# A change to a kernel

A Trainium2 kernel in raw Bass. Each change is traced through the code before it is run; then its result is given, and at the end why.

## The inputs

From the reference program:

~~~python
D_MODEL = 1024
BATCH = 1
SEQ = 1024
DEPTH = 1
DEC_BATCH = 8
DEC_SEQ = 4
PAST_LEN = 8192
PAGE_SIZE = 128
HEAD_DIM = 64
N_HEADS = 8
D_ATTN = N_HEADS * HEAD_DIM
D_CONV = D_MODEL - D_ATTN
CONV_WIDTH = 3
WINDOWS = (128, 512, 2048)
DILATIONS = (1, 4, 16)
MAX_WINDOW = max(WINDOWS)
Q_BLOCK = 128
D_IN = 3 * D_ATTN + 3 * D_CONV
D_FF = -(-8 * D_MODEL // (3 * 256)) * 256
RMS_EPS = 1e-6
ATTN_SCALE = HEAD_DIM ** -0.5
NEG_INF = -1e30
kernel_name = "hymba_longnet_shortconv_step"
_drawn_inputs = setup_inputs
def setup_inputs(seed: int = 0) -> dict:
    key = jax.random.key(seed)
    ks = jax.random.split(key, 16)
    f32 = jnp.float32
    n_buf = min(MAX_WINDOW, PAST_LEN)
    def nrm(k, shape, scale):
        return jax.random.normal(k, shape, f32) * scale
    return {
        'x_prompt': nrm(ks[0], (BATCH, SEQ, D_MODEL), 1.0),
        'x_sample': nrm(ks[1], (DEC_BATCH, DEC_SEQ, D_MODEL), 1.0),
        'state_attn_k': nrm(ks[2], (DEPTH, DEC_BATCH, n_buf, N_HEADS, HEAD_DIM), 1.0),
        'state_attn_v': nrm(ks[3], (DEPTH, DEC_BATCH, n_buf, N_HEADS, HEAD_DIM), 1.0),
        'state_conv': nrm(ks[4], (DEPTH, DEC_BATCH, CONV_WIDTH - 1, D_CONV), 1.0),
        'norm_mix_g': 1.0 + nrm(ks[5], (DEPTH, D_MODEL), 0.01),
        'w_in': nrm(ks[6], (DEPTH, D_MODEL, D_IN), D_MODEL ** -0.5),
        'w_conv': nrm(ks[7], (DEPTH, CONV_WIDTH, D_CONV), CONV_WIDTH ** -0.5),
        'w_out': nrm(ks[8], (DEPTH, D_ATTN + D_CONV, D_MODEL), (D_ATTN + D_CONV) ** -0.5),
        'norm_ffn_g': 1.0 + nrm(ks[9], (DEPTH, D_MODEL), 0.01),
        'w_gate': nrm(ks[10], (DEPTH, D_MODEL, D_FF), D_MODEL ** -0.5),
        'w_up': nrm(ks[11], (DEPTH, D_MODEL, D_FF), D_MODEL ** -0.5),
        'w_down': nrm(ks[12], (DEPTH, D_FF, D_MODEL), D_FF ** -0.5),
        'norm_final_g': 1.0 + nrm(ks[13], (D_MODEL,), 0.01),
    }
def setup_inputs(seed=0):
    import zlib
    import numpy as np
    out = dict(_drawn_inputs(seed))
    spreads = {}
    factors = {'norm_mix_g': 3.827,
     'norm_ffn_g': 39.864,
     'norm_final_g': 30.028,
     'state_attn_k': 2.942,
     'state_attn_v': 3.572}
    for name, (base, spread) in spreads.items():
        noise = np.random.default_rng([zlib.crc32(name.encode()), seed]).standard_normal(out[name].shape)
        drawn = base * np.exp(spread * noise) if base else spread * noise
        out[name] = __import__('jax').numpy.asarray(drawn.astype(out[name].dtype))
    for name, factor in factors.items():
        out[name] = (out[name] * factor).astype(out[name].dtype)
    return out
~~~

## The kernel

This version passes the check below. Parts that the changes do not touch are left out, as marked.

~~~python
from contextlib import ExitStack
import numpy as np
import concourse.bass as bass
from concourse import mybir
F32 = mybir.dt.float32
F32R = mybir.dt.float32r
I32 = mybir.dt.int32
I16 = mybir.dt.int16
ALU = mybir.AluOpType
ACT = mybir.ActivationFunctionType
AX = mybir.AxisListType
P = 128
# ... lines 13 to 15 left out
NB, NT = 8, 4
SAMP = NB * NT
TOK = PROMPT + SAMP
NC = 3
CH = TOK // NC
HEADS, HD = 8, 64
# ... lines 22 to 33 left out
HALF = ROW // 2
# ... lines 35 to 39 left out
RING = 3
# ... lines 41 to 46 left out
def f32(ap):
    return ap.bitcast(F32)
def build(nc, xT, w, gains, taps, conv_state, state_k, state_v, yT, kT, v_out, conv_tail):
    with ExitStack() as ctx:
        def sb(name, shape, dt=F32):
            return ctx.enter_context(nc.sbuf_tensor(name, shape, dt))
        def sem(name):
            return ctx.enter_context(nc.semaphore(name))
        with nc.sbuf_tensor("late", [P, 2, KT, TOK], F32) as late:
            pass
        act_hi = sb("act_hi", [P, KT, TOK], F32R)
        act_lo = sb("act_lo", [P, KT, TOK], F32R)
# ... lines 59 to 68 left out
        s_turn = sb("s_turn", [P, 8, P])
        work = sb("work", [P, 4244])
        age_i = sb("age_i", [P, 1024], I16)
        ident = sb("ident", [P, P])
        ones = sb("ones", [P, P])
# ... lines 74 to 78 left out
        row_neg, row_sum, row_rec = (sb(n, [P, 8]) for n in ("row_neg", "row_sum", "row_rec"))
        k_s = sb("k_s", [P, 4, SAMP])
        v_s = sb("v_s", [SAMP, DA])
        q_blk = sb("q_blk", [P, 4, NB, NT * HEADS])
# ... lines 83 to 88 left out
        head_mask = sb("head_mask", [P, HEADS, HD])
# ... lines 90 to 112 left out
        o_b = resid[:, 0:512]
        stack = [resid[:, 5376:8448], late[:, 1, 4:8, :].rearrange("p k t -> p (k t)")[:, 0:3072]]
        st_q = [s[:, 0:1024] for s in stack]
        st_k = [s[:, 1024:2048] for s in stack]
        st_v = [s[:, 2048:3072].rearrange("p (k e) -> p k e", k=KT) for s in stack]
# ... lines 118 to 123 stand in the diff
            if i == 0:
                return out32[:, :, :].rearrange("p a t -> p (a t)")[:, 1024 + P * h:1024 + P * h + P]
            if i == 1:
                return s_turn[:, 2 * h:2 * h + 2, :].rearrange("p a t -> p (a t)")
            base, room = ((3840, 768), (0, 896), (1792, 1024))[(i - 2) % 3]
            return resid[:, base + room * h:base + room * h + n]
        ps = ctx.enter_context(nc.psum_tensor("ps", [P, 8, 512], F32))
        q_d = nc.dram_tensor("q_d", [4, P, TOK], F32).ap()
        consts_in = sem("consts_in")
        x_in = [sem(f"x_in{k}") for k in range(KT)]
        w_in = [sem(f"w_in{i}") for i in range(STAGE)]
        rows_stored = [sem(f"rows_stored{i}") for i in range(OUT_RING)]
        k_ld, v_ld = [sem("k_ld0"), sem("k_ld1")], [sem("v_ld0"), sem("v_ld1")]
        qk_in, v_in = [sem("qk_in0"), sem("qk_in1")], [sem("v_in0"), sem("v_in1")]
        x2_in = [sem(f"x2_in{k}") for k in range(KT)]
        y_out = sem("y_out")
        made = sem("made")
# ... lines 141 to 147 stand in the diff
        s_scored, s_turned, s_pv, s_chan = sem("s_scored"), sem("s_turned"), sem("s_pv"), sem("s_chan")
        scored, turned, pv_done = sem("scored"), sem("turned"), sem("pv_done")
        sq_done, root, hi_done = sem("sq_done"), sem("root"), sem("hi_done")
        job_copied, h_copied, conv_hi = sem("job_copied"), sem("h_copied"), sem("conv_hi")
        s_exped, s_copied = sem("s_exped"), sem("s_copied")
        exped, act_copied, mix_hi, v_kept = sem("exped"), sem("act_copied"), sem("mix_hi"), sem("v_kept")
        h_sq, silu_done, hid_hi = sem("h_sq"), sem("silu_done"), sem("hid_hi")
        dve_chain = sem("dve_chain")
        mean_sq, y_done, lo_done = sem("mean_sq"), sem("y_done"), sem("lo_done")
        kept, own_put = sem("kept"), sem("own_put")
        c_used, b_used, tail_done = sem("c_used"), sem("b_used"), sem("tail_done")
# ... lines 159 to 165 stand in the diff
        def norm_slot(which, i):
            return sq6[i % 6] if which == 0 else out32[:, 2 + i % 2, :]
        def cols(c):
# ... lines 169 to 174 stand in the diff
        def _(sp):
            def unit(u, slot=None):
                if slot is not None or u >= STAGE:
                    sp.wait_ge(w_split, 2 * (u - STAGE) + 2)
                s = u % STAGE if slot is None else slot
                sp.dma_start(w_stage[:, s, :], w[u]).then_inc(w_in[s], 16)
            unit(0)
            sp.dma_start(g_sb[:, :, :], gains).then_inc(consts_in, 16)
            sp.dma_start(taps_sb[:, :, :], taps).then_inc(consts_in, 16)
            sp.dma_start(cst_sb[:, :, :, :], conv_state).then_inc(consts_in, 16)
            for k in range(KT):
                sp.dma_start(res[:, k, :], xT[:, k, :]).then_inc(x_in[k], 16)
            for u in range(1, 4):
                unit(u)
            def load_keys(m):
                b, hp = divmod(m, 4)
                if m >= 2:
                    sp.wait_ge(s_scored, m - 1)
                sp.dma_start(k_ring[m % 2][:, :, SAMP * (1 - b):SAMP * (1 - b) + KEYS],
                             state_k[hp, :, 4 * b:4 * b + 4, :]).then_inc(k_ld[m % 2], 16)
            def load_values(n):
                b, i = divmod(n, KBLK)
                if n >= 2:
                    sp.wait_ge(s_pv, n - 1)
                sp.dma_start(v_ring[n % 2], state_v[i, :, 4 * b:4 * b + 4, :]).then_inc(v_ld[n % 2], 16)
            for u in range(QK_UNITS):
                for j in range(NC * u, NC * u + NC):
                    n, c = QK_ORDER[j]
                    sp.wait_ge(job_copied, j + 1)
                    sp.dma_start((q_d[n] if n < 4 else kT[n - 4])[:, cols(c)],
                                 out32[:, j % OUT_RING, :]).then_inc(rows_stored[j % OUT_RING], 16)
                unit(u + 4)
                if u in FIRST_KEYS_BEHIND:
                    sp.wait_ge(y_done, NC * KT)
                    load_keys(FIRST_KEYS_BEHIND.index(u))
            for i in range(V_JOBS):
                j, vb, tt = QK_JOBS + i, i // VT, i % VT
                m = P if tt < VT - 1 else SAMP
                sp.wait_ge(job_copied, j + 1)
                sp.dma_start(v_out[tt * P:tt * P + m, 256 * vb:256 * vb + 256],
# ... lines 215 to 219 left out
                if i in SCORES_BEHIND:
                    load_keys(SCORES_BEHIND.index(i) + 2)
            unit(15)
            sp.wait_ge(job_done, QK_JOBS + V_JOBS)
# ... lines 224 to 248 left out
            def load_queries_keys(g):
                sp.dma_start(st_q[g % 2], q_d[g, :, 0:PROMPT]).then_inc(qk_in[g % 2], 16)
                sp.dma_start(st_k[g % 2], kT[g, :, 0:PROMPT]).then_inc(qk_in[g % 2], 16)
            def load_pair_values(g):
                sp.dma_start(st_v[g % 2], v_out[0:PROMPT, P * g:P * g + P].rearrange("(k p) n -> p k n", p=P)
                             ).then_inc(v_in[g % 2], 16)
            for s in range(OUT_RING):
                sp.wait_ge(rows_stored[s], 16 * ROWS_STORED[s])
            sp.wait_ge(s_scored, 8)
            sp.wait_ge(s_biased, 2)
# ... lines 259 to 261 left out
            sp.wait_ge(job_done, IN_JOBS)
            load_queries_keys(1)
            load_pair_values(1)
            for g in (2, 3):
                unit(25 + g)
                sp.wait_ge(scored, KT * (g - 1))
# ... lines 268 to 274 stand in the diff
                unit(u)
            with sp.Fori(0, 10) as it:
                for s in range(6):
                    unit(6 * it + 37 + s, (37 + s) % STAGE)
            unit(97)
            for i in range(NC * KT):
                c, k = divmod(i, KT)
                sp.wait_ge(y_done, 2 * NC * KT + i + 1)
                sp.dma_start(yT[:, k, cols(c)], res[:, k, cols(c)]).then_inc(y_out, 16)
            sp.wait_ge(tail_done, 4)
            sp.dma_start(conv_tail, tail_sb[:, :, :]).then_inc(y_out, 16)
            sp.wait_ge(y_out, 16 * (NC * KT + 1))
        @block.gpsimd
        def _(pool):
            chain = Chain(pool, pool_chain)
            chain(pool.memset(ident[:, :], 0.0))
            pool.memset(ones[:, :], 1.0).then_inc(made, 1)
            chain(pool.affine_select(out=ident[:, :], in_=ident[:, :], compare_op=ALU.not_equal, fill=1.0,
                                     base=0, pattern=[[-1, P]], channel_multiplier=1))
            def split(u, slot, stage, arrived, released, hi=None, lo=None):
                pool.wait_ge(w_in[stage], arrived)
                if released is not None:
                    pool.wait_ge(job_done, released)
                    pool.tensor_tensor(gate_cell[:, 0:1], ones[:, 0:1], ones[:, 0:1], ALU.mult)
# ... lines 299 to 301 left out
                pool.tensor_tensor(lo, w_stage[:, stage, :], f32(hi), ALU.subtract).then_inc(w_split, 1)
# ... lines 303 to 310 left out
            pool.iota(head_i, pattern=[[1, HEADS], [0, HD]], base=0, channel_multiplier=0)
# ... lines 312 to 315 left out
            pool.memset(q_blk[:, :, :, :], 0.0).then_inc(q_zeroed, 1)
            straight(1)
            straight(2)
            for i in range(1, NC * KT, 2):
                c, k = divmod(i, KT)
                pool.wait_ge(hi_done, i + 1)
                pool.tensor_tensor(act_lo[:, k, cols(c)], norm_slot(0, i), f32(act_hi[:, k, cols(c)]),
                                   ALU.subtract).then_inc(pool_lo, 1)
            def conv_low(p):
                pool.wait_ge(conv_hi, p + 1)
                pool.tensor_tensor(pair_lo[:, p, :], acc_c, f32(pair_hi[:, p, :]), ALU.subtract).then_inc(conv_lo, 1)
            for u in range(3, OUT0 + 1):
# ... lines 328 to 347 stand in the diff
                    return
                for i in range(NC * half, NC * half + NC):
                    f, c = divmod(i, NC)
                    pool.wait_ge(hid_hi, 12 * it + 6 * g + i + 1)
                    pool.tensor_tensor(pair_lo[:, 2 * (g % 2) + f, cols(c)], silu[:, f, cols(c)],
                                       f32(pair_hi[:, 2 * (g % 2) + f, cols(c)]), ALU.subtract).then_inc(hid_lo, 1)
            pool.wait_ge(pv_done, STEPS // 2)
# ... lines 355 to 366 left out
            for j, (n, c) in enumerate(LAST_ORDER):
                pool.wait_ge(h_sq, NC * KT + j + 1)
                if n == 0:
                    pool.tensor_copy(ssum[:, cols(c)], sq6[j % 6]).then_inc(last_ss, 1)
                else:
                    pool.wait_ge(last_ss, j)
                    pool.tensor_tensor(ssum[:, cols(c)], ssum[:, cols(c)], sq6[j % 6], ALU.add).then_inc(last_ss, 1)
        @block.tensor
        def _(pe):
# ... lines 376 to 382 left out
            def tile_job(bank, c, slot):
                for k in range(KT):
                    mm = three_pass(ps[:, bank, 0:CH], slot, k, slice(P * k, P * k + P),
                                    act_hi[:, k, cols(c)], act_lo[:, k, cols(c)], k == 0, k == KT - 1)
                mm.then_inc(job_done, 1)
            pe.wait_ge(made, 1)
            for k in range(KT):
                pe.wait_ge(sq_done, k + 1)
                for c in range(NC):
                    mm = pe.matmul(ps[:, c, 0:CH], ones[:, :], sq[k % 2][:, cols(c)], start=(k == 0), stop=(k == KT - 1))
                mm.then_inc(ss_done, 1)
# ... lines 394 to 402 left out
            def sample_scores(m):
# ... lines 404 to 409 left out
                for half in range(2):
                    for j in range(4):
                        mm = pe.matmul(ps[32 * j:32 * j + 32, half, 0:HALF], q_blk[:, hp, 4 * b + j, :],
                                       k_ring[m % 2][:, j, HALF * half:HALF * half + HALF], start=(hp == 0), stop=(hp == 3))
                mm.then_inc(s_scored, 1)
            def sample_turn(b):
                first, own = SAMP * (1 - b), KEYS * b
                pe.wait_ge(s_exped, b + 1)
                for i in range(KBLK):
                    mm = pe.transpose(ps[:, i // 4, P * (i % 4):P * (i % 4) + P],
                                      s_row[:, first + P * i:first + P * i + P], ident[:, :])
                pe.transpose(ps[0:SAMP, 1, 384:512], s_row[:, own:own + SAMP], ident[:, :]).then_inc(s_turned, 1)
            def sample_own_values(b):
# ... lines 423 to 426 left out
                for j in range(4):
                    pe.matmul(ps[32 * j:32 * j + 32, 2, :], s_turn[0:SAMP, 7, 32 * j:32 * j + 32], v_s[:, :],
                              start=True, stop=False)
            def sample_values(n):
                b, i = divmod(n, KBLK)
                pe.wait_ge(v_ld[n % 2], 16 * (n // 2 + 1))
                for j in range(4):
                    mm = pe.matmul(ps[32 * j:32 * j + 32, 2, :], s_turn[:, i, 32 * j:32 * j + 32], v_ring[n % 2][:, j, :],
                                   start=False, stop=(i == KBLK - 1))
                mm.then_inc(s_pv, 1)
            def sample_channels(b):
                pe.wait_ge(s_weighed, b + 1)
                for n in range(4):
                    mm = pe.matmul(ps[:, 2, 16 * n:16 * n + 16], o_b[:, P * n:P * n + P], sel_t[:, :],
                                   start=True, stop=True)
                mm.then_inc(s_chan, 1)
            for i in range(V_JOBS):
                j, vb, tt = QK_JOBS + i, i // VT, i % VT
                m = P if tt < VT - 1 else SAMP
                tk = slice(P * tt, P * tt + m)
# ... lines 447 to 449 left out
                for k in range(KT):
                    u = QK_UNITS + 2 * vb + k // 4
                    hi, lo = (last_hi, last_lo) if u == CONV0 - 1 else (w_hi[:, u % RING], w_lo[:, u % RING])
                    wc = slice(256 * (k % 4), 256 * (k % 4) + 256)
                    out = ps[0:m, IN_BANK + i % 6, 0:256]
                    pe.matmul(out, act_hi[:, k, tk], hi[:, wc], start=(k == 0), stop=False)
                    pe.matmul(out, act_hi[:, k, tk], lo[:, wc], start=False, stop=False)
                    mm = pe.matmul(out, act_lo[:, k, tk], hi[:, wc], start=False, stop=(k == KT - 1))
                mm.then_inc(job_done, 1)
                if i in SCORES_BEHIND:
                    sample_scores(SCORES_BEHIND.index(i))
            def scores(t):
# ... lines 462 to 472 left out
                for half in range(1 if n <= 512 else 2):
                    width = min(n - 512 * half, 512)
                    for h in range(2):
                        r = slice(HD * h, HD * h + HD)
                        mm = pe.matmul(ps[:, 2 * h + half, 0:width], st_q[g % 2][r, P * i:P * i + P],
                                       st_k[g % 2][r, 512 * half:512 * half + width], start=True, stop=True)
                mm.then_inc(scored, 1)
            def turn(t):
                for f in range(fills_through(t - 1), fills_through(t)):
                    h, k0, nk = FILLS[f][1:]
# ... lines 483 to 489 stand in the diff
                    mm.then_inc(turned, 1)
            def values(u, part):
                g, i = u // 4, 2 * (u % 4) + 1
                half = (i + 1) // 2
                if part == 0:
                    pe.wait_ge(v_in[g % 2], 16 * (g // 2 + 1))
                    pe.wait_ge(act_copied, copied_through(2 * u + 1, 0))
# ... lines 497 to 503 stand in the diff
                        r = slice(HD * h, HD * h + HD)
                        mm = pe.matmul(ps[r, 7, qs], st_v[g % 2][:, k, r], p_turn[h][u % 2][:, k, qs],
                                       start=(k == 0), stop=(k == i))
                if part:
                    mm.then_inc(pv_done, 1)
            def out_job(j):
                n, c = OUT_ORDER[j]
                unit_ready(OUT0 + n)
                if j < 2:
                    pe.wait_ge(biased, 2 * STEPS)
# ... lines 514 to 520 stand in the diff
                    if k == 3 and n == 0:
                        pe.wait_ge(mix_lo, STEPS // 2 - 2 + c)
                    mm = three_pass(ps[:, j % 6, 0:CH], (OUT0 + n) % RING, k, slice(P * k, P * k + P),
                                    hi[:, k % 4, cols(c)], lo[:, k % 4, cols(c)], i == 0, i == KT - 1)
                mm.then_inc(job_done, 1)
            def conv_bank_free(cj):
                if cj < 0:
                    pe.wait_ge(job_copied, QK_JOBS + 12 + conv_bank(cj) - IN_BANK + 1)
                    return
                p, r = divmod(cj, 9)
                pe.wait_ge((h_copied, c_used, b_used)[r // NC], NC * p + r % NC + 1)
            for cj in range(CONV_JOBS):
                n, c = divmod(cj, NC)
                if c == 0:
                    unit_ready(CONV0 + n)
                conv_bank_free(cj - CONV_RING)
                tile_job(conv_bank(cj), c, n % RING)
                if cj == 1:
                    sample_turn(0)
                if cj == 3:
                    pe.wait_ge(job_copied, QK_JOBS + V_JOBS)
                    sample_own_values(0)
                if cj in VALUES_BEHIND:
                    sample_values(VALUES_BEHIND.index(cj))
                for m in range(4):
                    if cj == LATE_SCORES_BEHIND[m]:
                        sample_scores(4 + m)
                if cj == 16:
                    sample_channels(0)
                if cj == 17:
                    sample_turn(1)
                if cj == 19:
                    sample_own_values(1)
                if cj in LATE_VALUES_BEHIND:
# ... lines 555 to 563 stand in the diff
            pe.wait_ge(b_used, 12)
            for t in range(2, STEPS):
                scores(t)
                turn(t - 2)
                if t >= 4:
                    values((t - 4) // 2, t % 2)
            pe.wait_ge(conv_lo, 4)
            pe.wait_ge(s_mixed, 2)
            turn(STEPS - 2)
            values(STEPS // 2 - 2, 0)
# ... lines 574 to 579 stand in the diff
            def sum_of_squares(which, c):
                pe.wait_ge((h_ss, last_ss)[which], chunk_end(which, c))
                if which == 0 and c == 2:
                    pe.wait_ge(mean_sq, NC + 1)
                bank = 6 + c % 2 if which == 0 else c
                pe.matmul(ps[:, bank, 0:CH], ones[:, :], ssum[:, cols(c)], start=True, stop=True).then_inc(ss_all, 1)
            for j in range(2, NC * KT):
                out_job(j)
                if j in SUMS_BEHIND:
                    sum_of_squares(0, SUMS_BEHIND.index(j))
            def gate_up(it, g, first=False):
# ... lines 591 to 598 left out
                for n in range(2 if first else 0, 4):
                    u = FFN0 + n if first else FFN0 + 6 * g - 2 + n
                    unit_ready(12 * it + u)
                    for c in range(NC):
                        if n >= 2:
                            i = FIRST_GATES.index((n - 2, c)) if first else 3 * (n - 2) + c
# ... lines 605 to 608 left out
            def down(it, g, last=False):
# ... lines 610 to 616 left out
                for i in range(NC * KT):
# ... lines 618 to 623 left out
                    for f in range(2):
                        hi, lo = (last_hi, last_lo) if last and f else (w_hi[:, (u0 + f) % RING], w_lo[:, (u0 + f) % RING])
                        hi, lo = hi[:, P * n:P * n + P], lo[:, P * n:P * n + P]
                        out = ps[:, 6 + i % 2, 0:CH]
# ... lines 628 to 630 left out
                        mm = pe.matmul(out, lo, x_hi, start=False, stop=(f == 1))
                    mm.then_inc(job_done, 1)
                    if last and i in LAST_SUMS_BEHIND:
                        sum_of_squares(1, LAST_SUMS_BEHIND.index(i))
# ... lines 635 to 643 left out
        def _(act):
            def copy(out, in_):
                return act.activation(out, in_, ACT.Copy)
# ... lines 647 to 649 left out
            def normal_hi(which, c):
                for k in range(KT):
                    i = KT * c + k
                    act.wait_ge(y_done, NC * KT * which + i + 1)
                    copy(act_hi[:, k, cols(c)], norm_slot(which, i)).then_inc(hi_done, 1)
# ... lines 655 to 663 left out
            for j in range(QK_JOBS + V_JOBS):
# ... lines 665 to 669 left out
                if j < QK_JOBS:
                    copy(out32[:, j % OUT_RING, :], ps[:, IN_BANK + j % 6, 0:CH]).then_inc(job_copied, 1)
                else:
# ... lines 673 to 675 left out
                    if tt == VT - 1:
                        copy(v_s[:, 256 * vb:256 * vb + 256], ps[0:m, IN_BANK + i % 6, 0:256]).then_inc(v_kept, 1)
                    copy(out32[0:m, j % OUT_RING, 0:256], ps[0:m, IN_BANK + i % 6, 0:256]).then_inc(job_copied, 1)
# ... lines 679 to 682 left out
            def sample_turned(b):
# ... lines 684 to 686 left out
                copy(s_turn[:, 0:4, :], ps[:, 0, :].rearrange("p (i r) -> p i r", i=4)).then_inc(s_copied, 1)
                copy(s_turn[:, 4:7, :], ps[:, 1, 0:384].rearrange("p (i r) -> p i r", i=3)).then_inc(s_copied, 1)
                copy(s_turn[0:SAMP, 7, :], ps[0:SAMP, 1, 384:512]).then_inc(s_copied, 1)
            def conv_gates(p):
# ... lines 691 to 694 left out
                for c in range(NC):
                    cj = 9 * p + c
                    act.wait_ge(job_done, QK_JOBS + V_JOBS + cj + 1)
                    copy(h_c[:, cols(c)], ps[:, conv_bank(cj), 0:CH]).then_inc(h_copied, 1)
            def conv_high(p):
                act.wait_ge(b_used, NC * p + NC)
                copy(pair_hi[:, p, :], acc_c).then_inc(conv_hi, 1)
# ... lines 702 to 712 left out
            def exponential(t, h):
                x = 2 * (t % 4) + h
                act.wait_ge(biased, 2 * t + h + 1)
                act.activation(prow(t, h), prow(t, h), ACT.Exp, scale=-1.0, bias=row_neg[:, x:x + 1],
                               accum_out=row_sum[:, x:x + 1]).then_inc(exped, 1)
            def turned_copies(t, h):
# ... lines 719 to 742 stand in the diff
                act.wait_ge(h_done, NC * KT * which + j + 1)
                if j >= 6:
                    act.wait_ge((h_ss, last_ss)[which], j - 5)
                act.activation(sq6[j % 6], res[:, n, cols(c)], ACT.Square).then_inc(h_sq, 1)
            for j in range(NC * KT):
                square(0, j)
                if j in SUMS_BEHIND:
                    take_root(1, SUMS_BEHIND.index(j))
                    normal_hi(1, SUMS_BEHIND.index(j))
            take_root(1, 2)
            normal_hi(1, 2)
            def gates(it, g, first=False):
                job = OUT_JOB0 + 24 if first else 72 * it + FFN_JOB0 + 36 * g
                for i in range(6):
# ... lines 757 to 760 left out
                    act.activation(silu[:, f, cols(c)], ps[:, 3 * f + c, 0:CH], ACT.Silu).then_inc(silu_done, 1)
                for i in range(6):
# ... lines 763 to 766 left out
                    copy(pair_hi[:, 2 * (g % 2) + f, cols(c)], silu[:, f, cols(c)]).then_inc(hid_hi, 1)
# ... lines 768 to 771 left out
            for j in range(NC * KT):
                square(1, j)
                if j - 1 in LAST_SUMS_BEHIND:
                    take_root(2, LAST_SUMS_BEHIND.index(j - 1))
            take_root(2, 2)
        @block.vector
        def _(dve):
            chain = Chain(dve, dve_chain)
            def count_steps(out, age, age_n, n_i, a, b, scale):
                yield chain(dve.tensor_scalar(n_i, age_n, 3, None, ALU.bitwise_and))
                yield chain(dve.tensor_scalar(b, n_i, 0.0, None, ALU.is_equal))
                yield chain(dve.scalar_tensor_tensor(a, age, 512.0, b, ALU.is_le, ALU.mult))
# ... lines 784 to 786 left out
                yield chain(dve.scalar_tensor_tensor(b, age, 2048.0, b, ALU.is_le, ALU.mult))
                yield chain(dve.tensor_tensor(a, a, b, ALU.add))
                yield chain(dve.scalar_tensor_tensor(a, age, 0.0, a, ALU.is_ge, ALU.mult))
                yield chain(dve.tensor_scalar(b, a, 0.0, MASKED * scale, ALU.is_equal, ALU.mult))
                yield chain(dve.tensor_scalar(out, a, 2.0, LN2 * scale, ALU.is_equal, ALU.mult))
                yield chain(dve.tensor_tensor(out, out, b, ALU.add))
                yield chain(dve.tensor_scalar(b, a, 3.0, LN3 * scale, ALU.is_equal, ALU.mult))
                yield chain(dve.tensor_tensor(out, out, b, ALU.add))
            def row_constants():
# ... lines 796 to 799 left out
                chain(dve.tensor_scalar(slope_i[:, :], row_f[:, 3:4], -2.0 ** 23, 129 * 2.0 ** 23, ALU.mult, ALU.add))
                chain(dve.tensor_scalar(slope_n[:, :], slope_i[:, :].bitcast(F32), -1.0, None, ALU.mult))
                chain(dve.tensor_scalar(head_mask[:, :, :], head_i, row_f[:, 3:4], None, ALU.is_equal))
                chain(dve.tensor_scalar(sel_t[:, :], col_i[:, :], row_f[:, 1:2], None, ALU.is_equal))
            def key_steps():
                token, turn = row_f[:, 1:2], row_f[:, 2:3]
                own = key_age.rearrange("p (n k) -> p n k", k=SAMP)[:, 0:30:29, :]
                ok = key_a.rearrange("p (n k) -> p n k", k=SAMP)[:, 0:30:29, :]
                yield chain(dve.tensor_scalar(key_age[:, SAMP:SAMP + KEYS], key_i[:, :], turn, None, ALU.add))
                yield chain(dve.tensor_scalar(own, own_i[:, :, :], token, None, ALU.add))
                yield chain(dve.tensor_scalar(ok, own, turn, None, ALU.is_le))
                yield chain(dve.scalar_tensor_tensor(own, own, 1.0, ok, ALU.add, ALU.mult))
                yield chain(dve.tensor_scalar(own, own, 1.0, None, ALU.subtract))
                yield chain(dve.tensor_copy(key_t, key_age))
                yield from count_steps(key_bias, key_age, key_t, key_n, key_a, key_b, 8.0)
                yield chain(dve.scalar_tensor_tensor(key_bias, key_age, slope_n[:, 0:1], key_bias, ALU.mult, ALU.add))
# ... lines 816 to 819 left out
            def mean_square(which, c):
# ... lines 821 to 825 left out
                dve.tensor_scalar(rstd[:, cols(c)], ps[:, bank, 0:CH], 1.0 / D, EPS, ALU.mult, ALU.add).then_inc(mean_sq, 1)
            def normal(which, c, k, dst):
# ... lines 828 to 830 left out
                dve.scalar_tensor_tensor(dst, res[:, k, cols(c)], g_sb[:, which, k:k + 1], rstd[:, cols(c)],
                                         ALU.mult, ALU.mult).then_inc(y_done, 1)
            def norm(which, c):
                def low(i):
# ... lines 835 to 838 left out
                    dve.tensor_tensor(act_lo[:, k, cols(c)], norm_slot(which, i), f32(act_hi[:, k, cols(c)]),
                                      ALU.subtract).then_inc(lo_done, 1)
# ... lines 841 to 859 left out
            def put_own(m):
                b, hp = divmod(m, 4)
                if m >= 2:
                    dve.wait_ge(s_scored, m - 1)
                dve.tensor_copy(k_ring[m % 2][:, :, KEYS * b:KEYS * b + SAMP],
                                k_s[:, hp, :].unsqueeze(1).broadcast_to([P, 4, SAMP])).then_inc(own_put, 1)
            for j in range(QK_JOBS + V_JOBS):
                dve.wait_ge(job_copied, j + 1)
                src = out32[:, j % OUT_RING, :]
                if j < QK_JOBS and QK_ORDER[j][1] == NC - 1:
# ... lines 870 to 872 left out
                    if n < 4:
                        for hh in range(2):
                            r = slice(HD * hh, HD * hh + HD)
                            dve.tensor_copy(q_blk[r, n, :, :].rearrange("p b (t h) -> p b t h", t=NT)[:, :, :, 2 * n + hh],
# ... lines 877 to 884 left out
                if j - QK_JOBS in SCORES_BEHIND:
                    put_own(SCORES_BEHIND.index(j - QK_JOBS) + 2)
# ... lines 887 to 889 left out
            def sample_biased(b):
                dve.wait_ge(s_scored, 4 * b + 4)
# ... lines 892 to 896 left out
                dve.tensor_tensor_reduce(
                    s_row.rearrange("p (a n) -> p a n", a=2), ps[:, 0:2, 0:HALF],
                    key_bias[:, SAMP * b:SAMP * b + ROW].rearrange("p (a n) -> p a n", a=2), -HD ** -0.5, 3e38,
                    ALU.add, ALU.min, s_neg[:, b:b + 1]).then_inc(s_biased, 1)
            def sample_weighed(b):
                dve.wait_ge(s_pv, KBLK * (b + 1))
                dve.wait_ge(s_scored, 8)
                chain(dve.reciprocal(s_rec[:, b:b + 1], s_sum[:, b:b + 1]))
                dve.scalar_tensor_tensor(o_b, ps[:, 2, :], s_rec[:, b:b + 1],
                                         head_mask[:, :, :].rearrange("p h d -> p (h d)"), ALU.mult,
                                         ALU.mult).then_inc(s_weighed, 1)
            def sample_kept(b):
                dve.wait_ge(s_chan, b + 1)
                dve.tensor_copy(o_s[:, :, 16 * b:16 * b + 16],
                                ps[:, 2, 0:64].rearrange("p (n t) -> p n t", n=4)).then_inc(s_kept, 1)
            def conv_gated(p):
                for c in range(NC):
                    cj = 9 * p + NC + c
                    dve.wait_ge(job_done, QK_JOBS + V_JOBS + cj + 1)
                    dve.wait_ge(h_copied, NC * p + c + 1)
                    gate = ps[:, conv_bank(cj), 0:CH]
                    if c < NC - 1:
                        dve.tensor_tensor(u_c[:, 2 + CH * c:2 + CH * c + CH], gate, h_c[:, cols(c)],
                                          ALU.mult).then_inc(c_used, 1)
                    else:
                        n = CH - SAMP
                        chain(dve.tensor_tensor(u_c[:, 2 + CH * c:2 + PROMPT], gate[:, 0:n], h_c[:, CH * c:PROMPT], ALU.mult))
                        dve.tensor_tensor(u_s[:, :, 2:6], gate[:, n:CH].rearrange("p (b t) -> p b t", b=NB),
                                          h_c[:, PROMPT:].rearrange("p (b t) -> p b t", b=NB),
                                          ALU.mult).then_inc(c_used, 1)
                chain(dve.tensor_copy(u_s[:, :, 0:2], cst_sb[:, p, :, :]))
                dve.wait_ge(c_used, NC * p + NC)
            def conv_taps(p):
# ... lines 930 to 932 left out
                for k in range(3):
                    w_k = taps_sb[:, p, k:k + 1]
                    for acc, u in ((acc_c[:, 0:PROMPT], u_c[:, k:k + PROMPT]), (acc_s, u_s[:, :, k:k + NT])):
                        if k == 0:
                            chain(dve.tensor_scalar(acc, u, w_k, None, ALU.mult))
                        else:
                            chain(dve.scalar_tensor_tensor(acc, u, w_k, acc, ALU.mult, ALU.add))
# ... lines 940 to 942 left out
            def conv_out(p, c):
                cj = 9 * p + 2 * NC + c
                dve.wait_ge(job_done, QK_JOBS + V_JOBS + cj + 1)
                dve.tensor_tensor(acc_c[:, cols(c)], ps[:, conv_bank(cj), 0:CH], acc_c[:, cols(c)],
                                  ALU.mult).then_inc(b_used, 1)
            def head_bias(g, h):
                chain(dve.scalar_tensor_tensor(bias_h[h][g % 2], age_i[:, :], -8.0 * SLOPE[2 * g + h], count8,
                                               ALU.mult, ALU.add))
            def biased_scores(t, h):
                i, x = t % KT, 2 * (t % 4) + h
                n = P * (i + 1)
                dve.tensor_tensor_reduce(
                    prow(t, h), ps[:, 2 * h:2 * h + 2, :].rearrange("p a b -> p (a b)")[:, 0:n],
                    bias_h[h][t // KT % 2][:, 896 - P * i:1024], -HD ** -0.5, 3e38, ALU.add, ALU.min,
                    row_neg[:, x:x + 1]).then_inc(biased, 1)
            def reciprocals(t):
                x = 2 * (t % 4)
                dve.wait_ge(exped, 2 * t + 2)
                dve.reciprocal(row_rec[:, x:x + 2], row_sum[:, x:x + 2]).then_inc(rec_done, 1)
            def turned_copies(t):
                for f in range(fills_through(t - 1), fills_through(t)):
                    if copies(f)[0] == 1:
                        dve.wait_ge(turned, f + 1)
# ... lines 966 to 976 stand in the diff
                    if last_use(t) is not None:
                        dve.wait_ge(turned, fills_through(last_use(t)))
                    biased_scores(t, 0)
                if 1 <= t <= STEPS:
                    reciprocals(t - 1)
# ... lines 982 to 988 stand in the diff
                    if t == 3:
                        dve.wait_ge(conv_lo, 4)
                    head_bias(t // KT + 1, t % KT - 3)
            sample_biased(0)
            conv_gated(0)
# ... lines 994 to 1003 left out
            sample_kept(0)
# ... lines 1005 to 1007 left out
            conv_gated(2)
            conv_taps(2)
            conv_out(2, 0)
            conv_out(2, 1)
# ... lines 1012 to 1021 stand in the diff
            step(1)
            conv_out(3, 2)
            dve.wait_ge(job_done, IN_JOBS)
            dve.wait_ge(s_kept, 2)
            dve.tensor_copy(act_hi[:, 0:4, PROMPT:TOK], o_s[:, :, :]).then_inc(s_mixed, 1)
            dve.wait_ge(s_mixed, 1)
            dve.tensor_tensor(act_lo[:, 0:4, PROMPT:TOK], o_s[:, :, :], f32(act_hi[:, 0:4, PROMPT:TOK]),
# ... lines 1029 to 1036 stand in the diff
                if which == 0:
                    dve.wait_ge(x2_in[n], 16)
                bank = j % 6 if which == 0 else 6 + j % 2
                dve.tensor_tensor(res[:, n, cols(c)], ps[:, bank, 0:CH], res[:, n, cols(c)],
                                  ALU.add).then_inc(h_done, 1)
            def add_squares(j):
# ... lines 1043 to 1046 left out
                else:
                    dve.wait_ge(h_ss, OUT_ORDER.index((n - 1, c)) + 1)
                    dve.tensor_tensor(ssum[:, cols(c)], ssum[:, cols(c)], sq6[j % 6], ALU.add).then_inc(h_ss, 1)
            for j in range(NC * KT):
# ... lines 1051 to 1053 left out
                if j in SUMS_BEHIND:
                    mean_square(1, SUMS_BEHIND.index(j))
                    norm(1, SUMS_BEHIND.index(j))
# ... lines 1057 to 1059 left out
            def hidden_of(it, g, first=False):
                job = OUT_JOB0 + 24 + 6 if first else 72 * it + FFN_JOB0 + 36 * g + 6
                for i in range(6):
                    f, c = divmod(i, NC)
                    dve.wait_ge(job_done, job + i + 1)
                    dve.wait_ge(silu_done, 12 * it + 6 * g + (FIRST_GATES.index((f, c)) if first else i) + 1)
                    dve.tensor_tensor(silu[:, f, cols(c)], ps[:, 3 * f + c, 0:CH], silu[:, f, cols(c)],
                                      ALU.mult).then_inc(hidden, 1)
            hidden_of(0, 0, first=True)
            with dve.Fori(0, 5) as it:
                for g in (1, 2):
                    hidden_of(it, g)
                    for i in range(NC * KT):
                        n, c = divmod(i, NC)
                        dve.wait_ge(job_done, 72 * it + FFN_JOB0 + 36 * g + 12 + i + 1)
                        dve.tensor_tensor(res[:, n, cols(c)], ps[:, 6 + i % 2, 0:CH], res[:, n, cols(c)],
                                          ALU.add).then_inc(added, 1)
            tiles = []
            for j in range(NC * KT):
# ... lines 1079 to 1081 left out
                if j - 1 in LAST_SUMS_BEHIND:
                    c = LAST_SUMS_BEHIND.index(j - 1)
# ... lines 1084 to 1090 left out
class Chain:
    def __init__(self, eng, sem):
        self.eng, self.sem, self.base, self.n = eng, sem, 0, 0
    def __call__(self, ins):
        ins.then_inc(self.sem, 1)
        self.n += 1
        self.eng.wait_ge(self.sem, self.base + self.n)
# ... lines 1098 to 1112 left out
STEPS = 4 * KT
# ... lines 1114 to 1126 left out
def jobs_through(u):
    if u < QK_UNITS:
        return QK_ORDER.index((u, NC - 1)) + 1
# ... lines 1130 to 1133 left out
    if u < FFN0:
        return IN_JOBS + OUT_ORDER.index((u - OUT0, NC - 1)) + 1
    if u < FFN0 + 2:
        return IN_JOBS + len(OUT_ORDER) + FIRST_GATES.index((u - FFN0, NC - 1)) + 1
# ... lines 1138 to 1147 left out
def conv_bank(cj):
    return 3 + cj % CONV_RING
def kept_through(j):
    return sum((2 if n < 4 else 1) for n, c in QK_ORDER[:j + 1] if c == NC - 1)
ROWS_STORED = [len(range(s, QK_JOBS + V_JOBS, OUT_RING)) for s in range(OUT_RING)]
def fills():
    out = []
    for t in range(STEPS):
        i = t % KT
# ... lines 1157 to 1163 stand in the diff
def copies(f):
    by = 1 if FILLS[f][2] else 0
    return by, sum(1 for g in FILLS[:f + 1] if (1 if g[2] else 0) == by)
def copied_through(t, by):
    return sum(1 for f in FILLS if f[0] <= t and (1 if f[2] else 0) == by)
# ... lines 1169 to 1195 left out
def kernel(x_prompt, x_sample, state_attn_k, state_attn_v, state_conv, norm_mix_g, w_in, w_conv, w_out,
# ... lines 1197 to 1220 left out
    k = k.transpose(2, 0, 1).reshape(TOK, HEADS, HD)
    v = v.reshape(TOK, HEADS, HD)
    tail = tail.transpose(2, 1, 0).reshape(18, D - DA)
    return (a(y[:PROMPT])[None], a(y[PROMPT:]).reshape(NB, NT, D),
            a(k[:PROMPT])[None, None], a(v[:PROMPT])[None, None], a(tail[:2])[None, None],
            a(k[PROMPT:]).reshape(1, NB, NT, HEADS, HD), a(v[PROMPT:]).reshape(1, NB, NT, HEADS, HD),
            a(tail[2:]).reshape(1, NB, 2, D - DA))
~~~

## The check

Each version is built for the chip and then run in the instruction-level simulator with its race detector on. The run must end, and the outputs must be finite and agree with the reference within bounds. A version can fail by a data race, a semaphore race, a deadlock, NaN or inf, wrong values, a read of memory that it has not written, or a refusal by the build. The simulator fills memory that was never written with NaN and refuses most reads of bytes that still belong to an earlier tile.

## Change 1, to the kernel above

~~~diff
--- before.py
+++ after.py
@@ -118,6 +118,8 @@
         late_p = late[:, 0, 4:8, :].rearrange("p k t -> p (k t)")
         p_turn = [[v_buf[:, b, :].rearrange("p (k t) -> p k t", k=KT) for b in range(2)],
                   [late_p[:, 2048 * b:2048 * b + 2048].rearrange("p (k t) -> p k t", k=KT) for b in range(2)]]
+        recip = [[q_blk[:, t, 4 * h:4 * h + 4, :].rearrange("p b x -> p (b x)") for h in range(2)] for t in range(4)]
+        o_mixed = [s_turn[:, 4 + 2 * b:6 + 2 * b, :].rearrange("p a t -> p (a t)") for b in range(2)]
         def prow(t, h):
             i = t % KT
             n = P * (i + 1)
@@ -141,7 +143,7 @@
         w_split = sem("w_split")
         pool_chain = sem("pool_chain")
         pool_lo = sem("pool_lo")
-        normed, last_ss = sem("normed"), sem("last_ss")
+        spread, last_ss = sem("spread"), sem("last_ss")
         conv_lo, q_zeroed = sem("conv_lo"), sem("q_zeroed")
         ss_done, ss_all = sem("ss_done"), sem("ss_all")
         job_done = sem("job_done")
@@ -159,7 +161,7 @@
         tables_done = sem("tables_done")
         s_biased, s_weighed, s_kept, s_mixed = sem("s_biased"), sem("s_weighed"), sem("s_kept"), sem("s_mixed")
         biased, rec_done = sem("biased"), sem("rec_done")
-        dve_copied, mix_lo = sem("dve_copied"), sem("mix_lo")
+        dve_copied, mixed, mix_lo = sem("dve_copied"), sem("mixed"), sem("mix_lo")
         h_done, h_ss = sem("h_done"), sem("h_ss")
         hidden, hid_lo, added = sem("hidden"), sem("hid_lo"), sem("added")
         block = ctx.enter_context(nc.Block())
@@ -169,6 +171,8 @@
             return slice(CH * c, CH * (c + 1))
         def fill_tiles(f):
             t, h, k0, nk = FILLS[f]
+            if h == 2:
+                return o_mixed[(t // 2 - 1) % 2], ps[:, 4 + f % 3, 0:256]
             return (p_turn[h][t // 2 % 2][:, k0:k0 + nk, P * (t % 2):P * (t % 2) + P],
                     ps[:, 4 + f % 3, 0:P * nk].rearrange("p (k t) -> p k t", k=nk))
         @block.sync
@@ -268,7 +272,7 @@
                 load_queries_keys(g)
                 sp.wait_ge(pv_done, 4 * (g - 1))
                 load_pair_values(g)
-            sp.wait_ge(turned, fills_through(STEPS - 1))
+            sp.wait_ge(turned, fills_through(STEPS))
             for k in range(KT):
                 sp.dma_start(res[:, k, :], xT[:, k, :]).then_inc(x2_in[k], 16)
             for u in range(OUT0 + 3 + STAGE, 37):
@@ -328,20 +332,33 @@
                 straight(u)
                 if u >= CONV0 + 5 and (u - CONV0 - 5) % 3 == 0:
                     conv_low((u - CONV0 - 5) // 3)
-            def normalise(t):
+            def spread_reciprocals(t):
                 pool.wait_ge(rec_done, t + 1)
+                if t == 0:
+                    pool.wait_ge(s_scored, 8)
+                if t >= 4:
+                    pool.wait_ge(turned, rec_fill((t - 4) // 2) + 1)
                 for h in range(2):
                     x = 2 * (t % 4) + h
-                    pool.tensor_scalar(prow(t, h), prow(t, h), row_rec[:, x:x + 1], None, ALU.mult).then_inc(normed, 1)
-            normalise(0)
-            normalise(1)
+                    pool.tensor_scalar(recip[t % 4][h], ident[:, :], row_rec[:, x:x + 1], None, ALU.mult).then_inc(spread, 1)
+            def mixed_low(u):
+                g, q = u // 4, 256 * (u % 4)
+                pool.wait_ge(mix_hi, u + 1)
+                pool.tensor_tensor(act_lo[:, g, q:q + 256], o_mixed[u % 2], f32(act_hi[:, g, q:q + 256]),
+                                   ALU.subtract).then_inc(mix_lo, 1)
+            spread_reciprocals(0)
+            spread_reciprocals(1)
             conv_low(3)
             for t in range(2, STEPS):
-                normalise(t)
+                spread_reciprocals(t)
+                if t % 2 == 0 and t >= 6:
+                    mixed_low((t - 6) // 2)
                 if t == KT:
                     straight(OUT0 + 1)
                 if t == 2 * KT:
                     straight(OUT0 + 2)
+            for u in range(STEPS // 2 - 3, STEPS // 2):
+                mixed_low(u)
             def hidden_low(it, u):
                 g, half = lows_behind(u)
                 if g is None:
@@ -483,7 +500,16 @@
                     if f >= 3:
                         copied, n = copies(f - 3)
                         pe.wait_ge((act_copied, dve_copied)[copied], n)
-                    pe.wait_ge(normed, 2 * t + h + 1)
+                    if h == 2:
+                        u = t // 2 - 1
+                        pe.wait_ge(spread, 4 * u + 4)
+                        for x in range(4):
+                            r = slice(HD * (x % 2), HD * (x % 2) + HD)
+                            mm = pe.matmul(ps[r, 4 + f % 3, P * (x // 2):P * (x // 2) + P], ones[:, r],
+                                           recip[(2 * u + x // 2) % 4][x % 2], start=True, stop=True)
+                        mm.then_inc(turned, 1)
+                        continue
+                    pe.wait_ge(exped, 2 * t + h + 1)
                     for k in range(nk):
                         mm = pe.transpose(ps[:, 4 + f % 3, P * k:P * k + P],
                                           prow(t, h)[:, P * (k0 + k):P * (k0 + k) + P], ident[:, :])
@@ -497,7 +523,7 @@
                     if copied_through(2 * u + 1, 1):
                         pe.wait_ge(dve_copied, copied_through(2 * u + 1, 1))
                     if u:
-                        pe.wait_ge(mix_lo, u)
+                        pe.wait_ge(mixed, u)
                 for k in range(half * part, half * part + half):
                     qs = slice(P, 256) if k == i else slice(0, 256)
                     for h in range(2):
@@ -514,7 +540,7 @@
                 if j >= 6:
                     pe.wait_ge(h_done, j - 5)
                 if j == 2:
-                    pe.wait_ge(act_copied, copied_through(STEPS - 1, 0))
+                    pe.wait_ge(act_copied, copied_through(STEPS, 0))
                     pe.wait_ge(dve_copied, copied_through(STEPS - 1, 1))
                 for i, k in enumerate((4, 5, 6, 7, 0, 1, 2, 3)):
                     hi, lo = (act_hi, act_lo) if k < 4 else (pair_hi, pair_lo)
@@ -555,9 +581,9 @@
                     sample_values(KBLK + LATE_VALUES_BEHIND.index(cj))
                 if cj == 31:
                     sample_channels(1)
-                if cj == 32:
+                if cj == 33:
                     scores(0)
-                if cj == 33:
+                if cj == 34:
                     scores(1)
             pe.wait_ge(h_copied, 12)
             pe.wait_ge(c_used, 12)
@@ -574,6 +600,7 @@
             out_job(0)
             turn(STEPS - 1)
             values(STEPS // 2 - 2, 1)
+            turn(STEPS)
             out_job(1)
             values(STEPS // 2 - 1, 0)
             values(STEPS // 2 - 1, 1)
@@ -719,24 +746,30 @@
                 for f in range(fills_through(t - 1), fills_through(t)):
                     if copies(f)[0] == 0 and FILLS[f][1] == h:
                         act.wait_ge(turned, f + 1)
-                        if t >= 4:
+                        if h == 2:
+                            if t >= 6:
+                                act.wait_ge(mix_lo, t // 2 - 2)
+                        elif t >= 4:
                             act.wait_ge(pv_done, t // 2 - 1)
                         copy(*fill_tiles(f)).then_inc(act_copied, 1)
             def mixed_high(u):
                 g, q = u // 4, 256 * (u % 4)
-                act.wait_ge(pv_done, u + 1)
-                copy(act_hi[:, g, q:q + 256], ps[:, 7, 0:256]).then_inc(mix_hi, 1)
+                act.wait_ge(mixed, u + 1)
+                copy(act_hi[:, g, q:q + 256], o_mixed[u % 2]).then_inc(mix_hi, 1)
             for t in range(STEPS + 2):
-                if t % 2 == 0 and t >= 6:
-                    mixed_high((t - 6) // 2)
                 for h in range(2):
                     if t >= 2:
                         turned_copies(t - 2, h)
                     if t < STEPS:
                         exponential(t, h)
+                if t >= 2:
+                    turned_copies(t - 2, 2)
+                if t % 2 == 0 and t >= 6:
+                    mixed_high((t - 6) // 2)
                 if t == 1:
                     conv_high(3)
             mixed_high(STEPS // 2 - 2)
+            turned_copies(STEPS, 2)
             mixed_high(STEPS // 2 - 1)
             def square(which, j):
                 n, c = H_ORDERS[which][j]
@@ -966,11 +999,10 @@
                         if t >= 4:
                             dve.wait_ge(pv_done, t // 2 - 1)
                         dve.tensor_copy(*fill_tiles(f)).then_inc(dve_copied, 1)
-            def mixed_low(u):
-                g, q = u // 4, 256 * (u % 4)
-                dve.wait_ge(mix_hi, u + 1)
-                dve.tensor_tensor(act_lo[:, g, q:q + 256], ps[:, 7, 0:256], f32(act_hi[:, g, q:q + 256]),
-                                  ALU.subtract).then_inc(mix_lo, 1)
+            def mixed_out(u):
+                dve.wait_ge(pv_done, u + 1)
+                dve.wait_ge(act_copied, copies(rec_fill(u))[1])
+                dve.tensor_tensor(o_mixed[u % 2], ps[:, 7, 0:256], o_mixed[u % 2], ALU.mult).then_inc(mixed, 1)
             def step(t):
                 if t < STEPS:
                     dve.wait_ge(scored, t + 1)
@@ -982,7 +1014,7 @@
                 if t < STEPS:
                     biased_scores(t, 1)
                 if t % 2 == 0 and t >= 6:
-                    mixed_low((t - 6) // 2)
+                    mixed_out((t - 6) // 2)
                 if t >= 2:
                     turned_copies(t - 2)
                 if t < STEPS - KT and t % KT in (3, 4):
@@ -1012,10 +1044,10 @@
             conv_out(2, 2)
             sample_weighed(1)
             conv_gated(3)
+            sample_kept(1)
             conv_taps(3)
             head_bias(0, 0)
             head_bias(0, 1)
-            sample_kept(1)
             conv_out(3, 0)
             step(0)
             conv_out(3, 1)
@@ -1029,8 +1061,8 @@
                               ALU.subtract).then_inc(s_mixed, 1)
             for t in range(2, STEPS + 2):
                 step(t)
-            mixed_low(STEPS // 2 - 2)
-            mixed_low(STEPS // 2 - 1)
+            mixed_out(STEPS // 2 - 2)
+            mixed_out(STEPS // 2 - 1)
             def add_product(which, j):
                 n, c = H_ORDERS[which][j]
                 dve.wait_ge(job_done, (OUT_JOB0, LAST_JOB0)[which] + j + 1)
@@ -1157,7 +1189,11 @@
         out += [(t, h, 0, min(i + 1, 4)) for h in range(2)]
         if i >= 4:
             out += [(t, h, 4, i - 3) for h in range(2)]
-    return out
+        if t >= 2 and t % 2 == 0:
+            out.append((t, 2, 0, 2))
+    return out + [(STEPS, 2, 0, 2)]
+def rec_fill(u):
+    return FILLS.index((2 * u + 2, 2, 0, 2))
 FILLS = fills()
 def fills_through(t):
     return sum(1 for f in FILLS if f[0] <= t)
~~~

### Trace

**Step 1. The diff in order.**
- Views: `recip[t][h]` is 128 columns of `q_blk`; `o_mixed[b]` is `s_turn` slots 4+2b and 5+2b (256 columns).
- Semaphores: `normed` becomes `spread`; `mixed` is new.
- `fill_tiles`: an h == 2 fill goes from bank 4+f%3, columns 0:256, to `o_mixed`.
- Sync: the x reload waits for `fills_through(STEPS)`.
- Pool: `normalise` becomes `spread_reciprocals`; `mixed_low` moves here from Vector.
- PE: `turn` gains the h == 2 branch, transposes wait on `exped`, `values` waits on `mixed`, job 2 waits for one more ACT copy, `scores(0)`/`scores(1)` move to cj 33/34, and `turn(STEPS)` is added.
- ACT: copies the h == 2 fills; `mixed_high` reads `o_mixed`.
- Vector: `mixed_out` multiplies bank 7 by `o_mixed`; `sample_kept(1)` moves earlier.
- `FILLS`: one reciprocal fill for even t >= 2, plus t = 32; `rec_fill(u)` has t = 2u+2.

**Step 2. Arithmetic.** P is now transposed without normalisation. The new matmul computes `ones[:, r].T @ diag(rec)`, giving 64 rows with rec[q] in column q. x%2 picks the head rows and x//2 the query tile, matching `ps[r, 7, qs]` and `p_turn` column P*(t%2). Off-diagonal zeros times a finite reciprocal stay finite. The `start=True` clears inside one bank hurt nothing, since nothing accumulates there. Output is fp32 PSUM, and `mixed_out` has one PSUM input. The Pool operands are all SBUF. The values are right if order holds.

**Step 3. Are the new homes free?** `q_blk` is read by `sample_scores`, eight times; Pool waits `s_scored, 8` at t = 0. Width is 4·32 = 128. `s_turn` slots 4..6 are last read by `sample_values` at b = 1, slot 7 by `sample_own_values(1)`. ACT writes them after `turned` for the t = 2 fill, issued later on PE, and matmuls complete in program order. `prow` with i = 1 takes slots 0..3, disjoint. Further aliases in unprinted lines cannot be examined.

**Step 4. `recip` reuse.** Pool t = 4 rewrites slot 0 after `turned >= rec_fill(0)+1`; that fill reads t = 0, 1. For t = 31 the wait is `rec_fill(13)`, which reads 26, 27. PE for u waits `spread >= 4u+4`, i.e. through t = 2u+1. Both directions are covered.

**Step 5. `row_rec` reuse: can Vector overwrite before Pool reads?** `reciprocals(4)` runs in `step(5)`, which first waits `scored >= 6`. PE issues `scores(5)` after `turn(2)`, whose reciprocal fill waited `spread >= 4`. So `spread_reciprocals(0)` is finished. At the tail, `reciprocals(31)` in step 32 needs Pool t = 27 finished: the fill in `turn(28)` (PE loop 30) waited `spread >= 56`, and step 31 waited on `scores(31)`, issued afterwards. The slot is safe.

**Step 6. Banks 4..6 and copy counts.** Within a t, ACT copies h = 0, 1, 2, the FILLS order of its class (k0 = 0). Thus `copies(f)[1]` remains its true count. A fill waits for the copy of f-3, same bank. For t = 32, f-3 is the h = 1, k0 = 0 fill of t = 31, copied in ACT iteration 33. Job 2 waits `copied_through(STEPS, 0)` before jobs 4 and 5 reach banks 4 and 5.

**Step 7. `o_mixed` lifetime.** For u = 0: ACT copy, `mixed_out(0)` after `act_copied` and `pv_done 1`, `mixed_high(0)` after `mixed 1`, Pool `mixed_low(0)` after `mix_hi 1`. The next writer of buffer 0 is u = 2 (t = 6), with `mix_lo >= 1`. At t = 32, u = 15 needs buffer 1 free of u = 13: `mix_lo >= 14`. Exact.

**Step 8. The removed PE wait on `mix_lo`.** `out_job(0)` reads `act_lo` groups 0..2 before its only `mix_lo` wait, at k == 3. Does anything now order those reads after Pool's writes? They need at most `mix_lo >= 12`. Before, `values(14, 0)` waited `mix_lo, 14`. Now it waits `act_copied >= copied_through(29, 0)`, which includes the t = 28 reciprocal fill, and ACT waited `mix_lo >= 28//2-2 = 12` before that copy. The order holds transitively. Group 3 is explicit: 14, 15, 16 for c = 0, 1, 2. Bank 7 is guarded by `mixed >= u`.

**Step 9. Earlier accesses to `act_lo`.** Pool writes groups 0..3, columns below 1024, after `mix_hi`, hence after `mixed` and `pv_done`, which PE raises behind all projection jobs. Vector's sample columns begin at PROMPT, while `p_turn` and `stack` use groups 4..7. No overlap.

**Step 10. Deadlock, middle trip.** ACT iteration 8 copies t = 6 and needs `mix_lo 1`: Pool t = 6, after `rec_done 7` (Vector step 7, needing ACT's exponentials of iteration 6) and `mix_hi 1` (ACT iteration 6). `mixed_out(0)` at step 6 needs `values(0,1)` of PE loop 5 and ACT's copy of iteration 4. Everything points backwards. `last_use` is unprinted, but `prow` bases rotate over three for i >= 2, and turning t-3 needs `spread` only up to t-4.

**Step 11. Deadlock, tail.** `out_job(0)` needs `mix_lo 14`: `mixed_low(13)` after Pool t = 31, with `rec_done 32` from step 32 and `mixed_high(13)` in ACT iteration 32, whose t = 30 copies need only `turn(30)`, issued before job 0, and `mix_lo 13`. `turn(STEPS)` needs `spread 64`, available from Pool t = 31. `out_job(2)` needs `mixed_low(14)`; `mixed_high(14)` precedes ACT's last reciprocal copy, which then needs `mix_lo 14`. `values(15,0)` waits for copies through t = 31 and `mixed 15`. The tail drains. Pool's final calls cover 13, 14, 15 after 0..12 in the loop.

**Step 12. The moved sample pieces.** `sample_kept(1)` follows `conv_gated(3)`, which waits through cj 32; PE's `sample_channels(1)` is at cj 31. Step 0 wants `scored 1`, now after cj 33, and stands behind `conv_out(3,0)`, also cj 33. Step 1 stands behind `conv_out(3,1)`, cj 34. PE's cj 35 depends on conv releases preceding step 0, if `CONV_RING` is 5; that constant and the waits heading `scores` are unprinted. Moving the bank-2 read earlier and scores later widens the margin.

**Step 13. `prow` and `res`.** Transposes wait `exped >= 2t+h+1`, the sole writer now. The x reload waits for every transpose.

**Step 14. Weighing.** No fault appears in the printed lines. The riskiest new access is job 0's read of `act_lo` groups 0..2 without an explicit `mix_lo` wait; ACT's `act.wait_ge(mix_lo, t // 2 - 2)` combined with PE's `copied_through(2 * u + 1, 0)` closes it. The remaining risk lies in unprinted aliases. The forecast is a pass.

Verdict before the run: it passes the check (chance of passing: 87 in 100).

### Result

The version passed the check.

## Why change 1 passed

A near version failed with a data race:

~~~text
PsumBankConflict: PSUM bank conflict (core 0): Activation READ(ps) and the earlier PE WRITE(ps) both use PSUM bank 7, partitions 0-31, and nothing orders them: the earlier instruction is PE instruction #2077 and engine Activation is only synchronized with PE instructions through #2076.
Prior Instruction I-3547 :  PE Matmult out=[dt.float32@ps_set+3584:[[4096, 64], [1, 256]]] in=[dt.float32@v_buf_set:[[4096, 128], [1, 256]], dt.float32@resid_set+7424:[[8448, 128], [1, 64]]] start_tensor_calc=True stop_tensor_calc=False tile_size=(128, 64) tile_position=(0, 0) 
[cut]
~~~

From that version to this one (the hunks that bear on the fault; 4 others are left out):

~~~diff
--- before.py
+++ after.py
@@ -173,4 +172,6 @@
         def fill_tiles(f):
             t, h, k0, nk = FILLS[f]
+            if h == 2:
+                return o_mixed[(t // 2 - 1) % 2], ps[:, 4 + f % 3, 0:256]
             return (p_turn[h][t // 2 % 2][:, k0:k0 + nk, P * (t % 2):P * (t % 2) + P],
                     ps[:, 4 + f % 3, 0:P * nk].rearrange("p (k t) -> p k t", k=nk))
@@ -500,4 +501,13 @@
                         copied, n = copies(f - 3)
                         pe.wait_ge((act_copied, dve_copied)[copied], n)
+                    if h == 2:
+                        u = t // 2 - 1
+                        pe.wait_ge(spread, 4 * u + 4)
+                        for x in range(4):
+                            r = slice(HD * (x % 2), HD * (x % 2) + HD)
+                            mm = pe.matmul(ps[r, 4 + f % 3, P * (x // 2):P * (x // 2) + P], ones[:, r],
+                                           recip[(2 * u + x // 2) % 4][x % 2], start=True, stop=True)
+                        mm.then_inc(turned, 1)
+                        continue
                     pe.wait_ge(exped, 2 * t + h + 1)
                     for k in range(nk):
@@ -515,10 +525,4 @@
                     if u:
                         pe.wait_ge(mixed, u)
-                    pe.wait_ge(spread, 4 * u + 4)
-                    for x in range(4):
-                        r = slice(HD * (x % 2), HD * (x % 2) + HD)
-                        mm = pe.matmul(ps[r, 7, 256 + P * (x // 2):384 + P * (x // 2)], ones[:, r],
-                                       recip[(2 * u + x // 2) % 4][x % 2], start=True, stop=True)
-                    mm.then_inc(rec_spread, 1)
                 for k in range(half * part, half * part + half):
                     qs = slice(P, 256) if k == i else slice(0, 256)
@@ -537,5 +541,5 @@
                     pe.wait_ge(h_done, j - 5)
                 if j == 2:
-                    pe.wait_ge(act_copied, copied_through(STEPS - 1, 0))
+                    pe.wait_ge(act_copied, copied_through(STEPS, 0))
                     pe.wait_ge(dve_copied, copied_through(STEPS - 1, 1))
                 for i, k in enumerate((4, 5, 6, 7, 0, 1, 2, 3)):
@@ -742,5 +747,8 @@
                     if copies(f)[0] == 0 and FILLS[f][1] == h:
                         act.wait_ge(turned, f + 1)
-                        if t >= 4:
+                        if h == 2:
+                            if t >= 6:
+                                act.wait_ge(mix_lo, t // 2 - 2)
+                        elif t >= 4:
                             act.wait_ge(pv_done, t // 2 - 1)
                         copy(*fill_tiles(f)).then_inc(act_copied, 1)
@@ -749,12 +757,5 @@
                 act.wait_ge(mixed, u + 1)
                 copy(act_hi[:, g, q:q + 256], o_mixed[u % 2]).then_inc(mix_hi, 1)
-            def reciprocals_copy(u):
-                act.wait_ge(rec_spread, u + 1)
-                if u >= 2:
-                    act.wait_ge(mix_lo, u - 1)
-                copy(o_mixed[u % 2], ps[:, 7, 256:512]).then_inc(rec_copied, 1)
             for t in range(STEPS + 2):
-                if t % 2 == 1 and t >= 5:
-                    reciprocals_copy((t - 5) // 2)
                 for h in range(2):
                     if t >= 2:
@@ -762,4 +763,6 @@
                     if t < STEPS:
                         exponential(t, h)
+                if t >= 2:
+                    turned_copies(t - 2, 2)
                 if t % 2 == 0 and t >= 6:
                     mixed_high((t - 6) // 2)
@@ -767,5 +770,5 @@
                     conv_high(3)
             mixed_high(STEPS // 2 - 2)
-            reciprocals_copy(STEPS // 2 - 1)
+            turned_copies(STEPS, 2)
             mixed_high(STEPS // 2 - 1)
             def square(which, j):
@@ -999,5 +1002,5 @@
             def mixed_out(u):
                 dve.wait_ge(pv_done, u + 1)
-                dve.wait_ge(rec_copied, u + 1)
+                dve.wait_ge(act_copied, copies(rec_fill(u))[1])
                 dve.tensor_tensor(o_mixed[u % 2], ps[:, 7, 0:256], o_mixed[u % 2], ALU.mult).then_inc(mixed, 1)
             def step(t):
@@ -1187,5 +1190,9 @@
         if i >= 4:
             out += [(t, h, 4, i - 3) for h in range(2)]
-    return out
+        if t >= 2 and t % 2 == 0:
+            out.append((t, 2, 0, 2))
+    return out + [(STEPS, 2, 0, 2)]
+def rec_fill(u):
+    return FILLS.index((2 * u + 2, 2, 0, 2))
 FILLS = fills()
 def fills_through(t):
~~~

The riskiest place is ACT's PSUM read of the spread reciprocals.

The near version put them in `ps[r, 7, 256 + ...]`, and `values` went straight on to write bank 7, columns 0:256. Of PE's semaphores ACT waited only for `rec_spread`, raised by the last reciprocal matmul.

The message fits exactly. PE #2077 writes `ps_set+3584` (7 × 512), 256 wide. It reads `v_buf` and `resid_set+7424` (5376 + 2048), which is the k = 0, h = 0 matmul of `values`. ACT was synchronised through #2076. The ACT read is likely `copy(o_mixed[u % 2], ps[:, 7, 256:512])`.

Separate columns do not help. The message's rule, and the PSUM page's, is that two engines on one bank and quadrant need an order.

Here the reciprocals are a fill in bank `4 + f % 3`. The next PE writer of that bank in `turn` is fill f+3, which first waits for the copy through `copies(f - 3)`. The last fill is covered by `pe.wait_ge(act_copied, copied_through(STEPS, 0))` before job 2.

In the attention steps ACT no longer touches bank 7: the reciprocals are copied from banks 4 to 6, and `mixed_high` reads `o_mixed`. Vector's read in `mixed_out(u)` follows `pv_done, u + 1`, and PE's `values(u + 1, 0)` waits until `mixed` reaches u + 1. The simulator pass is no run on a chip.

The trace in hindsight. The forecast was right. Step 6 decided it: each new fill's bank is held until its copy, and the count for f-3 at t = 32 recounts correctly. Step 8's last line closes bank 7.

Step 9 is false where it says "`p_turn` and `stack` use groups 4..7": `p_turn[0]` lies in `v_buf` and `stack[0]` in `resid[:, 5376:8448]`. Its conclusion about `act_lo` then rests on where `v_buf` lies, which is left out.

Step 11 is false where it says that ACT's t = 30 copies "need only" `turn(30)` and `mix_lo 13`: the h = 0 and h = 1 copies also wait for `pv_done` 14. `values(13, 1)` raises it in PE loop 31, before job 0, so the tail still drains. Step 13 is false where it calls `exped` the mark of the "sole writer" of `prow`: Vector's `biased_scores` writes `prow` too, and ACT's exponential, which waits for `biased`, is only the last writer. That is enough for the transposes. The other waits in steps 4, 5, 7 and 10 recount as stated. Steps 8 and 11 also lean on `OUT_ORDER`, and step 12 on `CONV_RING` and the head of `scores`, all left out. For this check the pass settles those doubts, along with the unseen aliases of step 3.

To carry over. When a small result is placed in spare columns of a PSUM bank that the matmul engine goes on writing, check that each of its later writes to that bank and quadrant is ordered against the other engine's read; a wait of the reader on the producer orders only one side.
